# A change to a kernel

A Trainium2 kernel in Tile. Each change is traced through the code before it is run; then its result is given, and at the end why.

## The inputs

From the reference program:

~~~python
D_MODEL = 1024
BATCH = 1
SEQ = 256
DEPTH = 2
GRID_W = 64
CTX_LEN = 256
HEAD_DIM = 64
NA_HEADS = 4
WIN_H = 8
WIN_W = 16
GQA_Q_HEADS = 8
GQA_KV_HEADS = 2
GQA_GROUP = GQA_Q_HEADS // GQA_KV_HEADS
MLA_HEADS = 4
MLA_Q_RANK = 256
MLA_KV_RANK = 128
MLA_NOPE_DIM = 64
MLA_ROPE_DIM = 32
MLA_V_DIM = 64
ROPE_THETA = 10000.0
Q_BLOCK = 128
N_BRANCHES = 3
FFN_DIM = 2816
N_EXPERTS = 8
TOP_K = 2
EXPERT_DIM = 2816
EXPERT_ROW_BLOCK = 256
NORM_EPS = 1e-6
N_DENSE = (DEPTH + 1) // 2
N_MOE = DEPTH // 2
NA_WIDTH = NA_HEADS * HEAD_DIM
GQA_WIDTH = GQA_Q_HEADS * HEAD_DIM
MLA_WIDTH = MLA_HEADS * MLA_V_DIM
KV_SIZES = (NA_WIDTH, NA_WIDTH, GQA_KV_HEADS * HEAD_DIM, GQA_KV_HEADS * HEAD_DIM, MLA_KV_RANK, MLA_ROPE_DIM)
Q_SIZES = (NA_WIDTH, GQA_WIDTH, MLA_Q_RANK)
KV_WIDTH = sum(KV_SIZES)
Q_WIDTH = sum(Q_SIZES)
GATE_WIDTH = N_BRANCHES * D_MODEL
IN_WIDTH = KV_WIDTH + Q_WIDTH + GATE_WIDTH
NA_SCALE = HEAD_DIM ** -0.5
GQA_SCALE = HEAD_DIM ** -0.5
~~~

The reference program's inputs, by name, type and shape:

~~~text
x: float32 [1, 256, 1024]
c: float32 [1, 1024]
ctx: float32 [1, 256, 1024]
c_ctx: float32 [1024]
w_ada: float32 [2, 1024, 6144]
b_ada: float32 [2, 6144]
norm_mix: float32 [2, 1024]
norm_ffn: float32 [2, 1024]
w_in: float32 [2, 1024, 5024]
q_norm_gqa: float32 [2, 64]
k_norm_gqa: float32 [2, 64]
q_lora_norm: float32 [2, 256]
kv_lora_norm: float32 [2, 128]
w_uq: float32 [2, 256, 384]
w_ukv: float32 [2, 128, 512]
rpb: float32 [2, 4, 15, 31]
w_o_na: float32 [2, 256, 1024]
w_o_gqa: float32 [2, 512, 1024]
w_o_mla: float32 [2, 256, 1024]
w_out: float32 [2, 1024, 1024]
w_ffn_gu: float32 [1, 1024, 5632]
w_ffn_dn: float32 [1, 2816, 1024]
w_router: float32 [1, 1024, 8]
w_moe_gu: float32 [1, 8, 1024, 5632]
w_moe_dn: float32 [1, 8, 2816, 1024]
norm_final: float32 [1024]
~~~

## The kernel

This version passes the check below. Parts that the changes do not touch are left out, as marked.

~~~python
from contextlib import ExitStack, contextmanager
import numpy as np
import concourse.bass as bass
import concourse.tile as tile
from concourse import mybir
from concourse.bass import ds
FT = mybir.dt.float32
F16 = mybir.dt.float16
I32 = mybir.dt.int32
AF = mybir.ActivationFunctionType
OP = mybir.AluOpType
AX = mybir.AxisListType
PSUM = bass.MemoryType.PSUM
D = 1024
KD = 8
NTOK = 512
NLAT = 256
FF = 2816
NF = 22
NE = 8
CAP = 96
VW = 416
WS = 2.0 ** 10
AS = 2.0 ** 3
PSC = 2.0 ** 10
US = 1.0 / (WS * AS)
EPS = 1e-6
MASKED = -1e30
MAGIC = float(0x5F1FFFF9)
NEWTON, NEWTON_A = 0.703952253, 2.38924456
CST_W = {}
def _blocks(w):
    k, n = w.shape
    return w.reshape(k // 128, 128, n).transpose(1, 0, 2)
def _chunk_tile(w, col_lists):
    return np.concatenate([_blocks(w[:, c]).reshape(128, -1) for c in col_lists], axis=1)
def _perm():
    return [np.concatenate([np.arange(64) + 64 * c, np.arange(64) + 64 * (4 + c)]) for c in range(4)]
# ... lines 39 to 79 left out
ORDER_IN = ["ckv_kg", "kna", "qna", "v0", "v1", "cq", "qg0", "qg1", "g0_0", "g0_1", "g0_2", "g0_3", "up", "wo0"]
def tile_width(name):
    if name in ("v0", "v1"):
        return 4 * VW
    if name == "up":
        return 1536
    if name.startswith("gw"):
        return 1536 if name[2] == "1" else 1280
    if name.startswith("dn"):
        return 1408
    return 2048
def stream_names(i):
    n = list(ORDER_IN) + [f"gw{b}_{d}" for b in (1, 2) for d in range(8)]
    n += [f"wout{j}" for j in range(4)]
    if i == 0:
        n += [f"gu{f}" for f in range(NF)] + [f"dn{d}_{s}" for d in range(8) for s in range(2)]
    return n
def offsets(names):
    o, off = {}, 0
    for n in names:
        o[n] = off
        off += 128 * tile_width(n)
    return o, off
def rope_tables():
    rows = (np.arange(NLAT) // 64).astype(np.float32)
    cols = (np.arange(NLAT) % 64).astype(np.float32)
    def ang(half):
        n = half // 2
        inv = np.power(np.float32(10000.0), -np.arange(n, dtype=np.float32) / np.float32(n)).astype(np.float32)
        return np.concatenate([rows[:, None] * inv, cols[:, None] * inv], axis=-1).T.astype(np.float32)
    a = ang(32)
    cosg = np.tile(np.cos(a), (4, 1)).astype(np.float32)
    sing = np.tile(np.sin(a), (4, 1)).astype(np.float32)
# ... lines 113 to 121 left out
def const_mats():
# ... lines 123 to 132 left out
    tri = np.tile((np.arange(8)[None, :] < np.arange(8)[:, None]).astype(np.float32).reshape(1, 64), (128, 1))
    slot = np.tile(np.arange(128, dtype=np.float32)[None], (128, 1))
# ... lines 135 to 138 left out
CM = {}
# ... lines 140 to 143 left out
CM_W = _o
CV = {}
# ... lines 146 to 150 left out
CV_W = _o
def vectors(c, c_ctx, b_ada, norm_mix, norm_ffn, norm_final, q_norm, k_norm, q_lora, kv_lora):
    col = lambda v: v.reshape(-1, 128).T
    parts = [np.stack([col(c[0]), col(c_ctx)], axis=2).reshape(128, 16)]
    parts += [col(b_ada[0]), col(b_ada[1]), col(norm_mix[0]), col(norm_mix[1]), col(norm_ffn[0]), col(norm_ffn[1]),
              col(norm_final)]
    for v in (q_norm, k_norm):
        for i in range(2):
            parts.append(np.concatenate([v[i], v[i]])[:, None])
    parts += [col(q_lora[0]), col(q_lora[1]), col(kv_lora[0]), col(kv_lora[1])]
    return np.concatenate(parts, axis=1)
def na_bias(rpb):
    q = np.arange(NLAT)
    r, j = q // 64, q % 64
    col0 = np.clip(j - 8, 0, 48)
    dr = r[None, :] - r[:, None] + 7
    dc = np.clip(j[None, :] - j[:, None], -15, 15) + 15
    inside = (j[None, :] >= col0[:, None]) & (j[None, :] < col0[:, None] + 16)
    b = np.where(inside[None, None], rpb[:, :, dr, dc], np.float32(MASKED))
    return np.ascontiguousarray(b.reshape(2, 4, 2, 128, 256).transpose(3, 0, 2, 1, 4))
def moe_tiles(w_gu, w_dn, w_router):
    g = w_gu.reshape(NE, KD, 128, 2, NF, 128)
    g = g.transpose(0, 4, 2, 3, 1, 5).reshape(NE, NF, 128, 2048)
    d = w_dn.reshape(NE, 22, 128, 2, 512).transpose(0, 3, 1, 2, 4).reshape(NE, 11, 4, 128, 512)
    d = d.transpose(0, 1, 3, 2, 4).reshape(NE, 11, 128, 2048)
    return np.concatenate([g, d], axis=1).reshape(-1), np.ascontiguousarray(_blocks(w_router)).reshape(128, 64)
# ... lines 177 to 198 left out
def trunk(tc, A, out):
    nc = tc.nc
    V, S, T, G = nc.vector, nc.scalar, nc.tensor, nc.gpsimd
    cnt = [0]
    def nm(p="t"):
        cnt[0] += 1
        return f"{p}{cnt[0]}"
    def mul(o, a, b):
        V.tensor_tensor(o, a, b, op=OP.mult)
    def add(o, a, b):
        V.tensor_tensor(o, a, b, op=OP.add)
    def stt(o, a, s, b, op0=OP.mult, op1=OP.mult, **kw):
        return V.scalar_tensor_tensor(o, a, s, b, op0=op0, op1=op1, **kw)
    def split(hi, lo, src, scale):
        h = S.activation(hi, src, AF.Copy, scale=scale)
        return h, stt(lo, src, scale, hi, OP.mult, OP.subtract)
    p0 = tc.alloc_tile_pool(name="p0", bufs=1)
    st = tc.alloc_tile_pool(name="st", bufs=1)
    pp = tc.alloc_tile_pool(name="pp", bufs=1, space=PSUM)
    def psum(tag, bufs):
        return lambda shape=(128, 512), dt=FT: pp.tile(list(shape), dt, tag=tag, bufs=bufs, name=nm("p" + tag))
    pa, pg, pb = psum("a", 4), psum("g", 2), psum("b", 2)
    def dram(name, off, w):
        src = A[name]
        return bass.AP(tensor=src.tensor, offset=src.offset + off, ap=[[w, 128], [1, w]])
    RAW, WB = 4, 3
# ... lines 225 to 227 left out
    issued = [None]
    def take(kind, slots):
        order = [g for g in slots for _ in range(g[2])]
        g = order[turn[kind] % len(order)]
        turn[kind] += 1
        return g
    def new_raw():
        pool, tag, n = take("raw", raw_slots)
        return pool.tile([128, 2048], FT, tag=tag, bufs=n, name=nm("raw"))
    def load_raw(name, off, w=2048):
        raw = new_raw()
        nc.sync.dma_start(raw[:, :w], dram(name, off, w))
        return raw
    def load_w(name, off, w=2048):
        return split_w(load_raw(name, off, w), w)
    def new_parts():
        pool, tag, n = take("wb", wb_slots)
        return [pool.tile([128, 2048], F16, tag=tag + h, bufs=n, name=nm("w" + h)) for h in "hl"]
    @contextmanager
    def behind(*instructions):
        with ExitStack() as stack:
            for i in instructions:
                stack.enter_context(tc.issue_after(i.ins))
            yield
    def split_w(raw, w, parts=None, step=1024):
        if parts is None:
            parts = new_parts()
        hi, lo = parts
        for a in range(0, w, step):
            b = min(w, a + step)
            issued[0] = split(hi[:, a:b], lo[:, a:b], raw[:, a:b], WS)
        return hi, lo
    def prod(ps, sh, sl, mh, ml, first, last):
        T.matmul(ps, sh, mh, start=first, stop=False)
        T.matmul(ps, sh, ml, start=False, stop=False)
        T.matmul(ps, sl, mh, start=False, stop=last)
    def mm3(ps, terms):
        n = len(terms)
        for i, t in enumerate(terms):
            prod(ps, *t, i == 0, i == n - 1)
    vec = p0.tile([128, CV_W], FT, name="vec")
    nc.scalar.dma_start(vec, A["vec"])
    cmat = p0.tile([128, CM_W], FT, name="cmat")
    nc.scalar.dma_start(cmat, A["cmat"])
    xT = p0.tile([128, KD, NTOK], FT, name="xT")
    for k in range(0, KD, 2):
        nc.sync.dma_start(xT[:, k:k + 2, :].rearrange("p a b -> p (a b)"), A["xt"][:, k * 512:(k + 2) * 512])
    ropet = p0.tile([128, 7 * 128], FT, name="ropet")
    rope = ropet[:, :768].rearrange("p (a b) -> p a b", a=3)
    rope_n = ropet[:, 768:].rearrange("p (t c) -> p t c", t=2)
    def cv(n):
        o, w = CV[n]
        return vec[:, o:o + w]
    def cm(n):
        o, w = CM[n]
        return cmat[:, o:o + w]
# ... lines 284 to 286 left out
    ident16 = p0.tile([128, 128], F16, name="ident16")
    V.tensor_copy(ident16, ident)
    cs = p0.tile([128, 8, 2], FT, name="cs")
    cst = p0.tile([128, 16], FT, name="cst")
# ... lines 291 to 294 left out
    c32 = p0.tile([128, 8, 32], FT, name="c32")
    G.memset(c32, 0.0)
    V.tensor_copy(c32[:, :, 0:2], cs)
    mod = [p0.tile([128, 48, 2], FT, name=f"mod{i}") for i in range(2)]
    am = p0.tile([128, 2, 2, 8, 2], FT, name="am")
    sm = p0.tile([128, 2, 2, 8, 2], FT, name="sm")
    rs_n = p0.tile([128, 3, 4], FT, name="rs_n")
    bscale = p0.tile([128, 128], FT, name="bscale")
    V.tensor_scalar(bscale, ident, 8.0 * AS * AS, None, op0=OP.mult)
    def late_consts():
        nc.sync.dma_start(ropet, A["rope"])
    def ada_tile(pool, cb, t):
        raw = load_raw("ada1", t * 128 * 2048)
        for j in range(2):
            ch = 2 * t + j
            for s in range(2):
                if s == 1 and ch >= 16:
                    continue
                scr = pool.tile([128, D], F16, tag="scr", bufs=1, name=nm("scr"))
                stt(scr, raw[:, j * D:(j + 1) * D], 0.5, cb[:, s, :], OP.mult, OP.mult,
                    accum_out=mod[1][:, ch, s:s + 1])
# ... lines 316 to 322 left out
        half, what = divmod(g, 3)
# ... lines 324 to 332 left out
    def ada0_sums(c):
        ps = pg()
        for s in range(2):
            w = load_raw("ada0", (2 * c + s) * 128 * 2048)
            for k in range(4):
                T.matmul(ps[32 * k:32 * k + 32], c32[:, 4 * s + k, :], w[:, 512 * k:512 * k + 512],
                         start=(s == 0), stop=(s == 1))
        row = st.tile([128, 512], FT, tag="sq", bufs=3, name=nm("row"))
        S.copy(row, ps)
        return row
    def ada0_cols(row, ch):
        pm = pb([128, 4, 2])
        for k in range(4):
            T.matmul(pm[:, k], row[:, 128 * k:128 * k + 128], cm("pick"), start=True, stop=True)
        m = mod[0][:, ch:ch + 4, :]
        add(m, pm, cv("b0")[:, ch:ch + 4, None].to_broadcast([128, 4, 2]))
        return m
    def first_mod(half):
        d = slice(4 * half, 4 * half + 4)
        rows = [ada0_sums(2 * half + j) for j in range(2)]
        m = ada0_cols(rows[0], 8 + 4 * half)
        u = am[:, 0, 0, d]
        V.tensor_scalar(u, m, 1.0, AS, op0=OP.add, op1=OP.mult)
        mul(u, u, cv("nm0")[:, d, None].to_broadcast([128, 4, 2]))
        m = ada0_cols(rows[1], 4 * half)
        V.tensor_scalar(sm[:, 0, 0, d], m, AS, None, op0=OP.mult)
    def ada0_jobs():
        q = []
        for c in range(4, 12):
            q.append(lambda c=c: ada0_cols(ada0_sums(c), 4 * c))
            if c % 2:
                q.append(lambda g=c // 2: ada_group(0, g))
        return q
    def ada1_jobs(pool):
        cb = pool.tile([128, 2, D], FT, name="cb")
        cbf = cb.rearrange("p a b -> p (a b)")
        def prep():
            nc.sync.dma_start(cbf, bass.AP(tensor=A["cc"].tensor, offset=A["cc"].offset, ap=[[0, 128], [1, 2 * D]]))
            t = new_raw()
            S.activation(t, cbf, AF.Tanh, scale=0.5)
            stt(cbf, t, 1.0, cbf, OP.add, OP.mult)
# ... lines 374 to 379 left out
    def rsqrt(y, v, t):
        V.tensor_scalar(t.bitcast(I32), v.bitcast(I32), 1, None, op0=OP.logical_shift_right)
        V.tensor_scalar(y.bitcast(I32), t.bitcast(I32), -1.0, MAGIC, op0=OP.mult, op1=OP.add)
        mul(t, y, y)
        stt(t, t, -0.375 * NEWTON, v, OP.mult, OP.mult)
        stt(y, t, 0.375 * NEWTON * NEWTON_A, y, OP.add, OP.mult)
        mul(t, y, y)
        stt(v, t, 64.0 / 9.0, v, OP.mult, OP.mult)
        stt(t, v, -10.0 / 3.0, v, OP.add, OP.mult)
        stt(y, t, 5.0, y, OP.add, OP.mult)
    class Norm:
        def __init__(self, i, half, parts):
            self.i, self.half, self.parts = i, half, parts
            self.o = 128 * parts[0][0]
            self.n = 128 * (parts[-1][1] - parts[0][0])
            self.acc, self.lastsq, self.pr = {}, {}, {}
            self.late = 0
        def square(self, p, k):
            t0, t1 = self.parts[p]
            n = 128 * (t1 - t0)
            if k == 0:
                self.acc[p] = st.tile([128, n], FT, tag="acc", bufs=2, name=nm("acc"))
                S.activation(self.acc[p], xT[:, 0, 128 * t0:128 * t1], AF.Square)
                return
            sq = st.tile([128, 512], FT, tag="sq", bufs=3, name=nm("sq"))[:, :n]
            S.activation(sq, xT[:, k, 128 * t0:128 * t1], AF.Square)
            if self.late and k > self.late:
                self.partial(p, sq, False, k == KD - 1)
                return
            if k < KD - 1:
                add(self.acc[p], self.acc[p], sq)
            else:
                self.lastsq[p] = sq
            if self.late and k == self.late:
                self.ps = [pg([128, 1]), pa([128, 1])]
                self.partial(p, self.acc[p], True, False)
        def stats(self, p):
            self.sums(p)
            self.spread(p)
        def partial(self, p, x, first, last):
            t0, t1 = self.parts[p]
            for t in range(t0, t1):
                c = slice(128 * (t - t0), 128 * (t - t0) + 128)
                T.matmul(self.ps[t - t0], x[:, c], e_one, start=first, stop=last)
# ... lines 424 to 437 left out
        def spread(self, p):
            t0, t1 = self.parts[p]
            pr = pb()
            for t in range(t0, t1):
                T.transpose(pr[:, (t - t0) * 128:(t - t0 + 1) * 128], rs_n[:, 1, t:t + 1].to_broadcast([128, 128]), ident)
            self.pr[p] = pr[:, :128 * (t1 - t0)]
        def alloc(self):
            self.hh = st.tile([128, KD, self.n], F16, name=nm("hh"), tag="hh", bufs=1)
            self.hl = st.tile([128, KD, self.n], F16, name=nm("hl"), tag="hl", bufs=1)
        def apply(self, p, ks=range(KD)):
            t0, t1 = self.parts[p]
            i, half = self.i, self.half
            for k in ks:
                u = st.tile([128, 512], FT, tag="sq", bufs=3, name=nm("hu"))
                for s in range(2):
# ... lines 453 to 459 left out
                    stt(self.hl[:, k, h], uu, sm[:, i, half, k, s:s + 1], self.hh[:, k, h], OP.add, OP.subtract)
    def group(nrm, jobs, ks=range(KD)):
        for k in ks:
            for ps, w, j, c in jobs:
                o = j * 1024 + k * 128
                c = slice(c.start - nrm.o, c.stop - nrm.o)
                prod(ps, w[0][:, o:o + 128], w[1][:, o:o + 128], nrm.hh[:, k, c], nrm.hl[:, k, c],
                     k == 0, k == KD - 1)
    CTX, LAT, ALL = slice(0, 256), slice(256, 512), slice(0, NTOK)
    def token_slice(nrm, p):
        t0, t1 = nrm.parts[p]
        return slice(128 * t0, 128 * t1)
    def residual(ps, d, c, gate, o=0):
        for s in range(2):
            a, b = max(c.start, 256 * (1 - s)), min(c.stop, 256 * (2 - s))
            if a < b:
                stt(xT[:, d, a:b], ps[:, a - o:b - o], gate(s), xT[:, d, a:b], OP.mult, OP.add)
    def start(pool, nrm):
        raw_slots.append((pool, "raw2", 8))
        offs, _ = offsets(stream_names(0))
# ... lines 480 to 489 left out
        jobs = [(p4[0], wa, 0, ALL), (p4[1], wa, 1, ALL), (p4[2], wb, 0, ALL), (p4[3], wb, 1, ALL)]
# ... lines 491 to 496 left out
    def mixer(pool, i, ada_q, nrm, nxt, first=None):
        last = i == 1
# ... lines 499 to 501 left out
        offs, _ = offsets(stream_names(i))
        NF_ = 8 if last else 8
        def ada(n):
            for _ in range(n):
                if ada_q:
                    ada_q.pop(0)()
        def W(name, n=0):
            r = load_w(f"ws{i}", offs[name], tile_width(name))
            ada(n)
            return r
        def ft(name="f"):
            return pool.tile([128, NTOK], FT, tag="f", bufs=NF_, name=nm(name))
        def hl_tile(p, n, name, full=False):
            tag, b = ("h", 36) if not last else (("h", 13) if full else ("hq", 24))
            w = NTOK if full else nq
            return (pool.tile([p, w], F16, tag=tag, bufs=b, name=nm(name)),
                    pool.tile([p, w], F16, tag=tag, bufs=b, name=nm(name)))
        def proj(w, j, c):
            ps = pg()[:, :c.stop - c.start]
            group(nrm, [(ps, w, j, c)])
            return ps
        def up_proj(ps, w, offs_, mov):
            mm3(ps, [(w[0][:, o:o + 128], w[1][:, o:o + 128], m[0], m[1]) for o, m in zip(offs_, mov)])
        macc = pool.tile([128, KD, nq], FT, name=nm("macc"), tag="macc")
# ... lines 526 to 538 left out
        t_q = range(2 if last else 0, 4)
        def keep(ps, c):
            r, q = ft("rq"), ft("sqq")
            S.activation(q[:, c], ps, AF.Square, scale=US)
            V.tensor_scalar(r[:, c], ps, US, None, op0=OP.mult)
            return r, q
        def inv_rms(tiles, sets):
            t0, nt, n = tiles[0], len(tiles), sum(x[1] for x in sets)
            ps = pb([128, nt, n])
            sv = pool.tile([128, 3, nt, n], FT, tag="sv", bufs=3, name=nm("sv"))
# ... lines 549 to 559 left out
        def bcast(rstd, tiles, s, two):
            ps = pb()
            if two:
                xp = ft("xp").rearrange("p (t a b) -> p t a b", t=4, a=2)[:, :len(tiles)]
                S.copy(xp, rstd[:, :, s:s + 2][:, :, :, None].to_broadcast([128, len(tiles), 2, 64]))
            for j, t in enumerate(tiles):
                src = xp[:, j].rearrange("p a b -> p (a b)") if two else rstd[:, j, s:s + 1].to_broadcast([128, 128])
                T.transpose(ps[:, t * 128:(t + 1) * 128], src, ident)
            return ps
        def normed(r, c, ps_r, g):
            stt(r[:, c], r[:, c], g, ps_r[:, c])
        def turned(dst, r, c):
            pr = pg()
            T.matmul(pr[:, :256], cm("rot"), r[:, LAT], start=True, stop=True)
            t2 = ft("rt")[:, :NLAT]
            mul(t2, pr[:, :256], rope[:, 1, :])
            mul(r[:, LAT], r[:, LAT], rope[:, 0, :])
            add(r[:, LAT], r[:, LAT], t2)
            split(dst[0], dst[1], r[:, c], AS)
        def rope32(dst, ps, cl, clat):
            tmp = ft("rt")[:, :NLAT]
            stt(tmp[64:96], ps[96:128, clat], US, rope[96:128, 2, :])
            stt(dst[64:96, clat], ps[64:96, clat], US, rope[64:96, 2, :])
            add(dst[64:96, clat], dst[64:96, clat], tmp[64:96])
            if cl is not None:
                S.activation(dst[64:96, cl], ps[64:96, cl], AF.Copy, scale=US)
# ... lines 586 to 595 left out
        def qna_proj(j):
            if j == 0:
                qna.append(W("qna"))
            k_ = qn2[j]
            ps = proj(qna[0], j, qs)
            split(k_[0], k_[1], ps, AS * US)
            qna.append(k_)
# ... lines 603 to 607 left out
        def head_bias(h):
            b = pool.tile([128, NTOK], FT, tag="b", bufs=4, name=nm("bias")) if last else ft("bias")
            b = b.rearrange("p (t k) -> p t k", t=2)
            src = A["bias"]
            nc.sync.dma_start(b, bass.AP(tensor=src.tensor, offset=src.offset + i * 2048 + h * 256,
                                         ap=[[4096, 128], [1024, 2], [1, 256]]))
            return b
        def load_biases(c):
            for a in range(2):
                biases[2 * c + a] = head_bias(2 * c + a)
        vh = pool.tile([128, 4, 640], F16, name=nm("vh"), tag="vh")
        vl = pool.tile([128, 4, 640], F16, name=nm("vl"), tag="vl")
        krn = pool.tile([128, 4, 32], FT, name=nm("krn"), tag="krn")
        krp = pool.tile([128, 4, 96], FT, name=nm("krp"), tag="krp")
        G.memset(krp, 0.0)
        w0, w1 = W("v0"), W("v1")
        def value(t):
            ps = pa()[:, :VW]
            ts_ = slice(t * 128, t * 128 + 128)
            terms = []
            for k in range(KD):
                ww, o = (w0, VW * k) if k < 4 else (w1, VW * (k - 4))
                terms.append((nrm.hh[:, k, ts_], nrm.hl[:, k, ts_], ww[0][:, o:o + VW], ww[1][:, o:o + VW]))
            mm3(ps, terms)
            split(vh[:, t, :384], vl[:, t, :384], ps[:, :384], AS * US)
            S.activation(krn[:, t] if t >= 2 else krp[:, t, 64:], ps[:, 384:], AF.Copy, scale=US)
# ... lines 634 to 647 left out
        def gate0(d):
            if d % 2 == 0:
                gw[0] = W(f"g0_{d // 2}")
            S.activation(macc[:, d], proj(gw[0], d % 2, qs), AF.Tanh, scale=0.5 * US)
        cnq, qg, km, qm = [], [], [], []
        class Latent:
            def __init__(self):
                self.r, self.q = [], []
            def proj(self):
                if not self.r:
                    self.w = W("cq")
                r, q = keep(proj(self.w, len(self.r), qs), qs)
                self.r.append(r)
                self.q.append(q)
            def sums(self):
                self.rstd = inv_rms(t_q, [(self.q, 1, 256)])
            def spread(self):
                ps = bcast(self.rstd, t_q, 0, 0)
                for j, r in enumerate(self.r):
                    h = hl_tile(128, nq, "cn")
                    stt(r[:, qs], r[:, qs], cv(f"ql{i}")[:, j:j + 1], ps[:, qs])
                    split(h[0], h[1], r[:, qs], AS)
                    cnq.append(h)
        class Grouped:
            def __init__(self, g):
                self.g, self.r, self.q = g, [], []
            def proj(self):
                if not self.r:
                    self.w = W(f"qg{self.g}")
                r, q = keep(proj(self.w, len(self.r), qs), qs)
                self.r.append(r)
                self.q.append(q)
            def sums(self):
                self.rstd = inv_rms(t_q, [([q], 2, 64) for q in self.q])
            def spread(self):
                for j in range(2):
                    normed(self.r[j], qs, bcast(self.rstd, t_q, 2 * j, 1), cv(f"qn{i}"))
            def turn(self):
                for r in self.r:
                    k_ = hl_tile(128, nq, "qg")
                    turned(k_, r, qs)
                    qg.append(k_)
# ... lines 690 to 705 left out
        def mla_keys(hp):
            ps = pg()
            up_proj(ps, gw[1], [1024 + 128 * hp], [cn0])
            for a in range(2):
                split(km[2 * hp + a][0][0:64], km[2 * hp + a][1][0:64], ps[64 * a:64 * a + 64], AS * US)
        def mla_query(h):
            ps = pg()
            up_proj(ps[:, :nq], gw[1], [512 * k + 128 * h for k in range(2)], cnq)
            split(qm[h][0][0:64], qm[h][1][0:64], ps[0:64, :nq], AS * US)
            r32 = ft("r32")
            rope32(r32, ps, None if last else CTX, slice(nq - 256, nq))
            split(qm[h][0][64:96], qm[h][1][64:96], r32[64:96, :nq], AS)
        def mla_values():
            for t in range(4):
                ps = pg()[:, :256]
                ts_ = slice(t * 128, t * 128 + 128)
                mm3(ps, [(cn0[0][:, ts_], cn0[1][:, ts_], gw[1][0][:, 1280:1536], gw[1][1][:, 1280:1536])])
                split(vh[:, t, 384:], vl[:, t, 384:], ps, AS * US)
# ... lines 724 to 728 left out
        def more_pairs():
            for c in range(4):
                pairs.append([(qg[c], 64 * a, kg, 64 * a, 64, 256 + 64 * a, 0.125, None) for a in range(2)] + [qg[c]])
            for c in range(2):
                pairs.append([(qm[2 * c + a], 0, km[2 * c + a], 0, 96, 384 + 128 * c + 64 * a, 96.0 ** -0.5, None)
                              for a in range(2)] + [ym[c]])
        def weights(hd, ps, lat_group):
            nk = 512 if lat_group else 256
            sc = hd[6] / (AS * AS)
            sml = pool.tile([128, 8], FT, tag="sml", bufs=6, name=nm("sml"))
            mx, nb, sums, rc = (sml[:, 2 * j:2 * j + 2] for j in range(4))
            P = [ft("P") for _ in range(2 if lat_group else 1)]
            P = [p[:] for p in P] if lat_group else [P[0][:, :256], P[0][:, 256:]]
# ... lines 742 to 751 left out
            pt = pool.tile([128, 2, 8, 128], F16, tag="pt", bufs=3, name=nm("pt"))
            for t in range(2):
                pn = pool.tile([128, 2, nk], F16, tag="pn", bufs=3, name=nm("pn"))
# ... lines 755 to 789 left out
        def merge0(d):
            if d == 0:
                gw[2] = W("wo0")
            ps = pg()[:, :nq]
            up_proj(ps, gw[2], [256 * d, 256 * d + 128], [p[2] for p in pairs[:2]])
            stt(macc[:, d], macc[:, d], 1.0, ps, OP.add, OP.mult)
# ... lines 796 to 812 left out
        def weave(us, dense):
            n, done = len(us), 0
            for u in range(n + 1):
# ... lines 816 to 820 left out
                jobs = [f for group_ in dense[done:upto] for f in group_]
                for j, f in enumerate(jobs):
                    if u and j == len(jobs) // 2:
                        values(*us[u - 1])
                    f()
                if u and not jobs:
                    values(*us[u - 1])
                done = upto
        f = lambda fn, *a: lambda: fn(*a)
        cq, g0, g1 = Latent(), Grouped(0), Grouped(1)
        prep = [[cq.proj, cq.proj],
# ... lines 832 to 834 left out
                [mla_prep, f(gate0, 2)]]
        if not last:
            load_biases(0)
        weave(units(0, 2), prep)
# ... lines 839 to 848 left out
        def out_proj(ps, w, a, c):
            c = slice(c.start - q0, c.stop - q0)
            up_proj(ps, w, [a * 1024 + k * 128 for k in range(KD)], [(mh[k][:, c], ml[k][:, c]) for k in range(KD)])
        halves = [token_slice(nxt, p) for p in range(len(nxt.parts))]
        def out_chunk(w, d, c):
            ps = (pa if d % 2 else pg)()[:, :c.stop - c.start]
            out_proj(ps, w, d % 2, c)
            residual(ps, d, c, lambda s: mod[i][:, 16 + d, s:s + 1], c.start)
            for p, h in enumerate(halves):
                if c in (qs, h):
                    nxt.square(p, d)
        for j in range(2):
            w = W(f"wout{j}")
            for a in range(2):
                out_chunk(w, 2 * j + a, qs)
        w = [W("wout2"), W("wout3")]
        if last:
            presplit.append(split_w(load_raw("wm", 0), 2048, step=2048))
        for p, c in enumerate(halves):
            for d in range(4, 8):
                out_chunk(w[d // 2 - 2], d, c)
                if last and p == 1 and d > 4:
                    (nxt.spread, lambda q: (nxt.alloc(), nxt.apply(q, range(4))), lambda q: None)[d - 5](0)
            if p == 0:
                (nxt.sums if last else nxt.stats)(0)
        while ada_q:
            ada_q.pop(0)()
    def ffn(pool, ada_q, nrm, nxt):
        offs, _ = offsets(stream_names(0))
        def W(name):
            r = load_w("ws0", offs[name], tile_width(name))
            if ada_q and name not in ("gu0", "gu1", "gu2"):
                ada_q.pop(0)()
            return r
        dh = pool.tile([128, NF, NTOK], F16, name="dh")
        dl = pool.tile([128, NF, NTOK], F16, name="dl")
        def act(f, p_g, p_u):
            t = pool.tile([128, NTOK], FT, tag="ft", bufs=2, name=nm("ft"))
            S.activation(t, p_g, AF.Silu, scale=US)
            mul(t, t, p_u)
            split(dh[:, f], dl[:, f], t, US * AS)
        nrm.alloc()
        w2 = [W("gu0"), W("gu1")]
        p4 = [pa() for _ in range(4)]
        for p in range(2):
# ... lines 894 to 897 left out
            group(nrm, [(p4[2 * f + a][:, c], w2[f], a, c) for f in range(2) for a in range(2)])
        act(0, p4[0], p4[1])
        act(1, p4[2], p4[3])
        for f in range(2, NF):
            w = W(f"gu{f}")
            p_g, p_u = pa(), pa()
            group(nrm, [(p_g, w, 0, ALL)])
            group(nrm, [(p_u, w, 1, ALL)])
            act(f, p_g, p_u)
        for d in range(8):
            ws = [W(f"dn{d}_{s}") for s in range(2)]
            if d == 7:
                while ada_q:
                    ada_q.pop(0)()
            for c in ([ALL] if d < 7 else [token_slice(nxt, p) for p in range(2)]):
                ps = pg()[:, :c.stop - c.start]
                mm3(ps, [(ws[f // 11][0][:, 128 * (f % 11):128 * (f % 11) + 128],
                          ws[f // 11][1][:, 128 * (f % 11):128 * (f % 11) + 128], dh[:, f, c], dl[:, f, c])
                         for f in range(NF)])
                residual(ps, d, c, lambda s: mod[0][:, 40 + d, s:s + 1], c.start)
                for p in range(2):
                    if c == ALL or c == token_slice(nxt, p):
                        nxt.square(p, d)
                if d == 7 and c == CTX:
                    nxt.stats(0)
    n_m0 = Norm(0, 0, [(0, 4)])
# ... lines 924 to 926 left out
    with tc.tile_pool(name="s0", bufs=1, reuse_waits="tile") as pool:
        p4_0 = start(pool, n_m0)
    with tc.tile_pool(name="m0", bufs=1, reuse_waits="tile") as pool:
        mixer(pool, 0, ada0_jobs(), n_m0, n_f0, p4_0)
    with tc.tile_pool(name="f0", bufs=1, reuse_waits="tile") as pool:
        ffn(pool, ada1_jobs(pool), n_f0, n_m1)
    px = tc.alloc_tile_pool(name="px", bufs=1, reuse_waits="tile")
    presplit = []
    wrf = px.tile([128, 64], FT, name="wrf")
    nc.scalar.dma_start(wrf, A["wr"])
    wrh = px.tile([128, 64], F16, name="wrh")
    wrl = px.tile([128, 64], F16, name="wrl")
    split(wrh, wrl, wrf, WS)
    lower = px.tile([128, 128], F16, name="lower")
    V.tensor_copy(lower, cm("lower"))
    ones16 = px.tile([128, 128], F16, name="ones16")
    V.memset(ones16, 1.0)
    with tc.tile_pool(name="m1", bufs=1, reuse_waits="tile") as pool:
        mixer(pool, 1, [], n_m1, n_f1)
    py_ = tc.alloc_tile_pool(name="py", bufs=1, reuse_waits="tile")
    hn = [py_.tile([128, 2, D], F16, name=f"hn{j}") for j in range(2)]
    posm = py_.tile([128, 2, NE], FT, name="posm")
    wsel = py_.tile([128, 2, NE, 2], F16, name="wsel")
    cnti = px.tile([128, 1], I32, name="cnti")
    slot = cm("slot")
    def route(pool):
        nrm = n_f1
        hh, hl = nrm.hh, nrm.hl
        pl = pg([128, 2, 8])
        def logits(t):
            ts_ = slice(128 * t, 128 * t + 128)
            mm3(pl[:, t, :], [(hh[:, k, ts_], hl[:, k, ts_], wrh[:, 8 * k:8 * k + 8], wrl[:, 8 * k:8 * k + 8])
                              for k in range(KD)])
            pts = [pa([128, D], F16) for _ in range(2)]
            for pt, src in zip(pts, (hh, hl)):
                for k in range(KD):
                    T.transpose(pt[:, 128 * k:128 * k + 128], src[:, k, ts_], ident16)
            return pts
# ... lines 965 to 968 left out
        nrm.apply(1)
        with behind(nrm.end):
            for j in range(2):
                c = S.copy(hn[j][:, 0, :], pts[j])
        pts = logits(1)
        with behind(c):
            c = S.copy(hn[1][:, 1, :], pts[1])
        V.tensor_copy(hn[0][:, 1, :], pts[0])
        L = pool.tile([128, 2, 8], FT, name="L")
        V.tensor_scalar(L, pl, US, None, op0=OP.mult)
        cmpt = pool.tile([128, 2, 8, 8], FT, name="cmpt")
        eqt = pool.tile([128, 2, 8, 8], FT, name="eqt")
        tri = cm("tri").rearrange("p (a b) -> p a b", a=8)
        sh = [128, 8, 8]
        for t in range(2):
            other, own = L[:, t, None, :].to_broadcast(sh), L[:, t, :, None].to_broadcast(sh)
            V.tensor_tensor(cmpt[:, t], other, own, op=OP.is_gt)
            V.tensor_tensor(eqt[:, t], other, own, op=OP.is_equal)
            mul(eqt[:, t], eqt[:, t], tri)
        add(cmpt, cmpt, eqt)
        rank = pool.tile([128, 2, 8], FT, name="rank")
        V.tensor_reduce(rank, cmpt, axis=AX.X, op=OP.add)
        sel = pool.tile([128, 2, 8], FT, name="sel")
        V.tensor_scalar(sel, rank, 1.5, None, op0=OP.is_lt)
        sel16 = pool.tile([128, 2, 8], F16, name="sel16")
        V.tensor_copy(sel16, sel)
        pq = pb([128, 3, 8])
        T.matmul(pq[:, 0], lower, sel16[:, 0], start=True, stop=True)
        T.matmul(pq[:, 1], ones16, sel16[:, 0], start=True, stop=False)
        T.matmul(pq[:, 1], lower, sel16[:, 1], start=False, stop=True)
        T.matmul(pq[:, 2], ones16, sel16[:, 0], start=True, stop=False)
        T.matmul(pq[:, 2], ones16, sel16[:, 1], start=False, stop=True)
        stt(posm, pq[:, 0:2], 1.0, sel, OP.add, OP.mult)
        V.tensor_scalar(posm, posm, -1.0, None, op0=OP.add)
        mxc = pool.tile([128, 1], FT, name="mxc")
        V.tensor_reduce(mxc, pq[:, 2], axis=AX.X, op=OP.max)
        V.tensor_copy(cnti, mxc)
        nm1 = pool.tile([128, 2], FT, name="nm1")
        V.tensor_reduce(nm1, L, axis=AX.X, op=OP.max)
        V.tensor_scalar(nm1, nm1, -1.0, None, op0=OP.mult)
        ex = pool.tile([128, 2, 8], FT, name="ex")
        with behind(c):
            for t in range(2):
                e_ = S.activation(ex[:, t], L[:, t], AF.Exp, bias=nm1[:, t:t + 1])
        with behind(e_):
            hi0 = S.activation(presplit[1][0], ahead[0], AF.Copy, scale=WS)
        mul(ex, ex, sel)
        sx = pool.tile([128, 2], FT, name="sx")
        V.tensor_reduce(sx, ex, axis=AX.X, op=OP.add)
# ... lines 1018 to 1020 left out
        V.tensor_copy(wsel[:, :, :, 0], ex)
        with behind(V.tensor_tensor(wsel[:, :, :, 1], ex, wsel[:, :, :, 0], op=OP.subtract)):
            issued[0] = hi0, stt(presplit[1][1], ahead[0], WS, presplit[1][0], OP.mult, OP.subtract)
        def rest(last):
            with behind(last, issued[0][1]):
                idle = pool.tile([128, 1], FT, name="idle")
                S.activation(idle, nm1[:, 0:1], AF.Silu)
                hi = S.activation(presplit[2][0], ahead[1], AF.Copy, scale=WS)
                issued[0] = hi, stt(presplit[2][1], ahead[1], WS, presplit[2][0], OP.mult, OP.subtract)
        return rest
    def slot_matrices(pool, es, pos, w, slots):
        n = len(es)
        P = pool.tile([128, 2, n, CAP], F16, tag=f"P{n}", bufs=1, name=nm("P"))
        for t in range(2):
            sh = [128, n, CAP]
            V.tensor_tensor(P[:, t], slots[:, None, :CAP].to_broadcast(sh), pos(t)[:, :, None].to_broadcast(sh),
                            op=OP.is_equal)
        PT = []
        for a in range(0, n, 2):
            m = min(2, n - a)
            pt = pb([128, 2, NLAT], F16)
            for e in range(m):
                for t in range(2):
                    T.transpose(pt[:CAP, e, 128 * t:128 * t + 128], P[:, t, a + e], ident16)
            if a < 4 < n:
                t_ = st.tile([128, 512], FT, tag="acc", bufs=2, name=nm("PT")).rearrange("p (e t) -> p e t", e=2)[:CAP]
            else:
                t_ = pool.tile([CAP, m, NLAT], FT, tag=f"PT{n}_{a}", bufs=1, name=nm("PT"))
            S.copy(t_, pt[:CAP, :m])
            PT += [t_[:, e] for e in range(m)]
        pw = pb([128, n, 2])[:CAP]
        for e in range(n):
            for t in range(2):
                T.matmul(pw[:, e], P[:, t, e], w(t)[:, e, :], start=(t == 0), stop=(t == 1))
        wsl = pool.tile([CAP, n], FT, tag=f"wsl{n}", bufs=1, name=nm("wsl"))
        V.tensor_reduce(wsl, pw, axis=AX.X, op=OP.add)
        V.tensor_scalar(wsl, wsl, 1.0 / (WS * PSC), None, op0=OP.mult)
        return [(wsl[:, e:e + 1], PT[e], lambda t, e=e: P[:, t, e]) for e in range(n)]
    turned = [None]
    def gather(pool, P):
        xg = pool.tile([128, KD, 2, CAP], F16, tag="xg", bufs=2, name=nm("xg"))
        for j in range(2):
            for h in range(2):
                ps = (pb if h else pa)([128, 4, CAP])
                for k in range(4):
                    for t in range(2):
                        kk = 4 * h + k
                        T.matmul(ps[:, k], hn[j][:, t, 128 * kk:128 * kk + 128], P(t), start=(t == 0), stop=(t == 1))
                turned[0] = S.copy(xg[:, 4 * h:4 * h + 4, j], ps)
        return xg
    def expert(pool, wsl, xg, tile_of, jobs, meanwhile, last=lambda *y: None, halves=(lambda *y: None,) * 2):
        n_hl = NF
        hdh = pool.tile([128, n_hl, CAP], F16, tag="hd", bufs=2, name=nm("hdh"))
        hdl = pool.tile([128, n_hl, CAP], F16, tag="hd", bufs=2, name=nm("hdl"))
        later = [last]
        def catch_up(keep=0):
            while len(later) > keep:
                with behind(*issued[0]):
                    later.pop(0)()
        for b in range(11):
            n, q = (4, b % 2) if b < 10 else (2, 0)
            if q == 0:
                ps = [pa([128, n, CAP]) for _ in range(2)]
            for j in range(2):
                w = tile_of(2 * b + j)
                for a in range(2):
                    for k in range(KD):
                        c = slice(1024 * a + 128 * k, 1024 * a + 128 * k + 128)
                        prod(ps[a][:, 2 * q + j], w[0][:, c], w[1][:, c], xg[:, k, 0], xg[:, k, 1], k == 0, k == KD - 1)
            if b:
                catch_up()
            if q or b == 10:
                t_ = pool.tile([128, 4, CAP], FT, tag="ht", bufs=2, name=nm("ht"))[:, :n]
                f = slice(2 * (b - q), 2 * (b - q) + n)
                S.activation(t_, ps[0], AF.Silu, scale=US)
                mul(t_, t_, ps[1])
                later.append(lambda f=f, t_=t_: split(hdh[:, f], hdl[:, f], t_, US * AS))
            if jobs and b > 1:
                jobs.pop(0)()
        while jobs:
            jobs.pop(0)()
        y = pool.tile([CAP, D], FT, tag="y", bufs=4, name=nm("y"))
        res = None
        def half(n, py):
            S.activation(y[:, 512 * n:512 * n + 512], py, AF.Copy, scale=wsl)
            halves[n](y)
        for j in range(44):
            n, f = divmod(j, NF)
            begin, end = j % NF == 0, j % NF == NF - 1
            if j % 4 == 0:
                w = tile_of(22 + j // 4)
            if j == 4:
                catch_up()
            if j == 12:
                res = meanwhile()
            if j == 32:
                catch_up()
            if begin:
                py = pg()[:CAP]
            c = slice(512 * (j % 4), 512 * (j % 4) + 512)
            T.matmul(py, hdh[:, f], w[0][:, c], start=begin, stop=False)
            T.matmul(py, hdh[:, f], w[1][:, c], start=False, stop=False)
            T.matmul(py, hdl[:, f], w[0][:, c], start=False, stop=end)
            if end:
                later.append(lambda n=n, py=py: half(n, py))
        return y, res, catch_up
    def combine(ys, nrm=None):
        def job(d):
            ps = pb()[:, :NLAT]
            for j, (y, PT) in enumerate(ys):
                T.matmul(ps, y[:, 128 * d:128 * d + 128], PT, start=(j == 0), stop=(j == len(ys) - 1))
            stt(xT[:, d, LAT], ps, g2s[:, d:d + 1], xT[:, d, LAT], OP.mult, OP.add)
            if nrm is not None:
                nrm.square(0, d)
        return [lambda d=d: job(d) for d in range(KD)]
    def finish(nrm):
        ot = new_raw().rearrange("p (k t) -> p k t", k=KD)
        for k in range(KD):
            S.activation(ot[:, k], xT[:, k, LAT], AF.Copy, scale=cv("nfin")[:, k:k + 1])
        nrm.stats(0)
        rows = out.rearrange("(k p) t -> p k t", p=128)
        for h in range(4):
            ks = slice(2 * h, 2 * h + 2)
            mul(ot[:, ks], ot[:, ks], nrm.pr[0][:, None, :].to_broadcast([128, 2, NLAT]))
            (nc.scalar if h % 2 else nc.sync).dma_start(rows[:, ks], ot[:, ks])
    g2s = px.tile([128, 8], FT, name="g2s")
    V.tensor_scalar(g2s, mod[1][:, 40:48, 0], WS, None, op0=OP.mult)
    with (tc.tile_pool(name="mo", bufs=1, reuse_waits="tile") as pool,
          tc.tile_pool(name="mr", bufs=1, reuse_waits="tile") as mr):
        raw_slots.append((mr, "raw2", 6))
        ahead = [load_raw("wm", t * 128 * 2048) for t in range(1, 4)]
        presplit.extend(new_parts() for _ in range(2))
        rest = route(pool)
        raw_slots.extend([(st, "hh", 1), (st, "hl", 1)])
        ys = []
        def moe_w(e, t):
            if e == 0 and t < len(presplit):
                return presplit[t]
            if e == 0 and t <= len(ahead):
                return split_w(ahead[t - 1], 2048, step=2048)
            return split_w(load_raw("wm", (33 * e + t) * 128 * 2048), 2048, step=2048)
        def matrices(a, b):
            return slot_matrices(pool, range(a, b), lambda t: posm[:, t, a:b], lambda t: wsel[:, t, a:b], slot)
        jobs, ys, late = [], [], lambda: None
        with behind(issued[0][0]):
            slots = matrices(0, 1)
            xg = gather(pool, slots[0][2])
        rest(turned[0])
        def other_slots():
            with behind(*issued[0]):
                slots.extend(matrices(1, NE))
        jobs = [other_slots]
        for e in range(NE):
            wsl, PT = slots[e][:2]
            if e == NE - 1:
                nrm = Norm(1, 0, [(2, 4)])
                nrm.late = 3
                expert(pool, wsl, xg, lambda t: moe_w(e, t), jobs, lambda: None, late,
                       [lambda y, n=n: [job() for job in combine([(y, PT)], nrm)[4 * n:4 * n + 4]]
                        for n in range(2)])[2]()
                break
            def next_slots():
                with behind(*issued[0]):
                    return gather(pool, slots[e + 1][2])
            y, xg, late = expert(pool, wsl, xg, lambda t: moe_w(e, t), jobs, next_slots, late)
            ys.append((y, PT))
            if e in (2, NE - 2):
                jobs, ys = combine(ys), []
        finish(nrm)
        del raw_slots[1:]
    most = nc.values_load(cnti[0:1, 0:1], min_val=0, max_val=NLAT)
    with tc.If(most > CAP):
        with tc.tile_pool(name="mo2", bufs=1) as pool, tc.tile_pool(name="dr", bufs=1,
                                                                    space=bass.MemoryType.DRAM) as dp:
            dpos = dp.tile([NE, 128, 2], FT, name="dpos")
            dsel = dp.tile([NE, 128, 4], F16, name="dsel")
# ... lines 1197 to 1200 left out
            for first_slot in range(CAP, NLAT, CAP):
                slot2 = pool.tile([128, 128], FT, tag="slot2", name=nm("slot2"))
                V.tensor_scalar(slot2, slot, float(first_slot), None, op0=OP.add)
                with tc.For_i(0, NE, 1) as e:
                    pe = pool.tile([128, 2], FT, tag="pe", name=nm("pe"))
                    we = pool.tile([128, 2, 2], F16, tag="we", name=nm("we"))
                    nc.sync.dma_start(pe, dpos[ds(e, 1)].rearrange("o p t -> (o p) t"))
                    nc.sync.dma_start(we.rearrange("p a b -> p (a b)"), dsel[ds(e, 1)].rearrange("o p t -> (o p) t"))
                    def tile_of(t):
                        raw = new_raw()
                        nc.sync.dma_start(raw, wm[ds(e, 1), t].rearrange("o p n -> (o p) n"))
                        return split_w(raw, 2048)
                    (wsl, PT, P), = slot_matrices(pool, range(1), lambda t: pe[:, t:t + 1], lambda t: we[:, t:t + 1],
                                                  slot2)
                    xg = gather(pool, P)
                    y, _, late = expert(pool, wsl, xg, tile_of, [], lambda: None)
                    late()
                    for job in combine([(y, PT)]):
                        job()
            nrm = Norm(1, 0, [(2, 4)])
            for k in range(KD):
                nrm.square(0, k)
            finish(nrm)
    return _close(tc, (py_, px, pp, st, p0))
def _close(tc, pools):
    for p in pools:
        p.release()
def kernel(**inputs):
    import concourse.bacc as bacc
    from concourse.bass_utils import run_bass_kernel_spmd
    arrays = host_arrays(**{k: np.asarray(v) for k, v in inputs.items()})
    nc = bacc.Bacc("TRN2", target_bir_lowering=False, num_devices=1)
    A = {k: nc.dram_tensor(f"in_{k}", v.shape, mybir.dt.from_np(v.dtype), kind="ExternalInput").ap()
         for k, v in arrays.items()}
    out = nc.dram_tensor("out_t", (D, NLAT), FT, kind="ExternalOutput").ap()
    with tile.TileContext(nc) as tc:
        trunk(tc, A, out)
    r = run_bass_kernel_spmd(nc, [{f"in_{k}": v for k, v in arrays.items()}], core_ids=[0])
    return np.ascontiguousarray(r.results[0]["out_t"].T)[None]
~~~

## The check

Each version is built for the chip and then run in the instruction-level simulator with its race detector on. The run must end, and the outputs must be finite and agree with the reference within bounds. A version can fail by a data race, a semaphore race, a deadlock, NaN or inf, wrong values, a read of memory that it has not written, or a refusal by the build. The simulator fills memory that was never written with NaN and refuses most reads of bytes that still belong to an earlier tile. Tile gives a tile its slot at its first write; tiles of one tag take their slots in the order in which the code first writes them, while other ready work may be reordered; a deadlock over slots is found when the kernel is built. The race detector takes semaphore waits and drains, with what follows from them, as order. Queue order serves between TensorE's matmuls and transposes, except in the row-tile case below; on another engine it does not order a compute instruction's write after an earlier compute instruction's read, whatever the distance. It also counts as data races, when nothing orders them, two engines on one PSUM bank and 32-partition quadrant, reads included; two matmuls from different row tiles of one tiling mode into one bank and quadrant; and two Pool instructions in which different Q7 cores both read or both write the same 16 partitions, the cores being counted from each operand's start partition. A wait on an engine's compute instruction covers its earlier compute instructions. Most reads of SBUF or PSUM bytes last written under another tensor's name are refused, padding included.

## Change 1, to the kernel above

~~~diff
--- before.py
+++ after.py
@@ -1056,8 +1056,19 @@
         V.tensor_reduce(wsl, pw, axis=AX.X, op=OP.add)
         V.tensor_scalar(wsl, wsl, 1.0 / (WS * PSC), None, op0=OP.mult)
         return [(wsl[:, e:e + 1], PT[e], lambda t, e=e: P[:, t, e]) for e in range(n)]
-    turned = [None]
-    def gather(pool, P):
+    turned, due, tick = [None], [], [0]
+    def put_off(n, job):
+        due.append((tick[0] + n, job))
+    def step(all_=False):
+        tick[0] += 1
+        while due and (all_ or due[0][0] <= tick[0]):
+            job = due.pop(0)[1]
+            if all_:
+                job()
+            else:
+                with behind(*issued[0]):
+                    job()
+    def gather(pool, P, n=0):
         xg = pool.tile([128, KD, 2, CAP], F16, tag="xg", bufs=2, name=nm("xg"))
         for j in range(2):
             for h in range(2):
@@ -1066,35 +1077,36 @@
                     for t in range(2):
                         kk = 4 * h + k
                         T.matmul(ps[:, k], hn[j][:, t, 128 * kk:128 * kk + 128], P(t), start=(t == 0), stop=(t == 1))
-                turned[0] = S.copy(xg[:, 4 * h:4 * h + 4, j], ps)
+                if n:
+                    put_off(n, lambda h=h, j=j, ps=ps: S.copy(xg[:, 4 * h:4 * h + 4, j], ps))
+                else:
+                    turned[0] = S.copy(xg[:, 4 * h:4 * h + 4, j], ps)
         return xg
-    def expert(pool, wsl, xg, tile_of, jobs, meanwhile, last=lambda *y: None, halves=(lambda *y: None,) * 2):
+    def expert(pool, wsl, xg, tile_of, jobs, meanwhile, halves=(lambda *y: None,) * 2):
         n_hl = NF
         hdh = pool.tile([128, n_hl, CAP], F16, tag="hd", bufs=2, name=nm("hdh"))
         hdl = pool.tile([128, n_hl, CAP], F16, tag="hd", bufs=2, name=nm("hdl"))
-        later = [last]
-        def catch_up(keep=0):
-            while len(later) > keep:
-                with behind(*issued[0]):
-                    later.pop(0)()
+        def tile(t):
+            w = tile_of(t)
+            step()
+            return w
+        def act(ps, f):
+            t_ = pool.tile([128, 4, CAP], FT, tag="ht", bufs=2, name=nm("ht"))[:, :f.stop - f.start]
+            S.activation(t_, ps[0], AF.Silu, scale=US)
+            mul(t_, t_, ps[1])
+            put_off(1, lambda: split(hdh[:, f], hdl[:, f], t_, US * AS))
         for b in range(11):
             n, q = (4, b % 2) if b < 10 else (2, 0)
             if q == 0:
                 ps = [pa([128, n, CAP]) for _ in range(2)]
             for j in range(2):
-                w = tile_of(2 * b + j)
+                w = tile(2 * b + j)
                 for a in range(2):
                     for k in range(KD):
                         c = slice(1024 * a + 128 * k, 1024 * a + 128 * k + 128)
                         prod(ps[a][:, 2 * q + j], w[0][:, c], w[1][:, c], xg[:, k, 0], xg[:, k, 1], k == 0, k == KD - 1)
-            if b:
-                catch_up()
             if q or b == 10:
-                t_ = pool.tile([128, 4, CAP], FT, tag="ht", bufs=2, name=nm("ht"))[:, :n]
-                f = slice(2 * (b - q), 2 * (b - q) + n)
-                S.activation(t_, ps[0], AF.Silu, scale=US)
-                mul(t_, t_, ps[1])
-                later.append(lambda f=f, t_=t_: split(hdh[:, f], hdl[:, f], t_, US * AS))
+                put_off(2, lambda ps=ps, f=slice(2 * (b - q), 2 * (b - q) + n): act(ps, f))
             if jobs and b > 1:
                 jobs.pop(0)()
         while jobs:
@@ -1108,13 +1120,9 @@
             n, f = divmod(j, NF)
             begin, end = j % NF == 0, j % NF == NF - 1
             if j % 4 == 0:
-                w = tile_of(22 + j // 4)
-            if j == 4:
-                catch_up()
+                w = tile(22 + j // 4)
             if j == 12:
                 res = meanwhile()
-            if j == 32:
-                catch_up()
             if begin:
                 py = pg()[:CAP]
             c = slice(512 * (j % 4), 512 * (j % 4) + 512)
@@ -1122,16 +1130,21 @@
             T.matmul(py, hdh[:, f], w[1][:, c], start=False, stop=False)
             T.matmul(py, hdl[:, f], w[0][:, c], start=False, stop=end)
             if end:
-                later.append(lambda n=n, py=py: half(n, py))
-        return y, res, catch_up
+                put_off(2, lambda n=n, py=py: half(n, py))
+        return y, res
     def combine(ys, nrm=None):
         def job(d):
             ps = pb()[:, :NLAT]
             for j, (y, PT) in enumerate(ys):
                 T.matmul(ps, y[:, 128 * d:128 * d + 128], PT, start=(j == 0), stop=(j == len(ys) - 1))
-            stt(xT[:, d, LAT], ps, g2s[:, d:d + 1], xT[:, d, LAT], OP.mult, OP.add)
-            if nrm is not None:
-                nrm.square(0, d)
+            def update():
+                stt(xT[:, d, LAT], ps, g2s[:, d:d + 1], xT[:, d, LAT], OP.mult, OP.add)
+                if nrm is not None:
+                    nrm.square(0, d)
+            if nrm is None:
+                put_off(2, update)
+            else:
+                update()
         return [lambda d=d: job(d) for d in range(KD)]
     def finish(nrm):
         ot = new_raw().rearrange("p (k t) -> p k t", k=KD)
@@ -1161,7 +1174,7 @@
             return split_w(load_raw("wm", (33 * e + t) * 128 * 2048), 2048, step=2048)
         def matrices(a, b):
             return slot_matrices(pool, range(a, b), lambda t: posm[:, t, a:b], lambda t: wsel[:, t, a:b], slot)
-        jobs, ys, late = [], [], lambda: None
+        ys = []
         with behind(issued[0][0]):
             slots = matrices(0, 1)
             xg = gather(pool, slots[0][2])
@@ -1175,17 +1188,17 @@
             if e == NE - 1:
                 nrm = Norm(1, 0, [(2, 4)])
                 nrm.late = 3
-                expert(pool, wsl, xg, lambda t: moe_w(e, t), jobs, lambda: None, late,
+                expert(pool, wsl, xg, lambda t: moe_w(e, t), jobs, lambda: None,
                        [lambda y, n=n: [job() for job in combine([(y, PT)], nrm)[4 * n:4 * n + 4]]
-                        for n in range(2)])[2]()
+                        for n in range(2)])
                 break
             def next_slots():
-                with behind(*issued[0]):
-                    return gather(pool, slots[e + 1][2])
-            y, xg, late = expert(pool, wsl, xg, lambda t: moe_w(e, t), jobs, next_slots, late)
+                return gather(pool, slots[e + 1][2], 2)
+            y, xg = expert(pool, wsl, xg, lambda t: moe_w(e, t), jobs, next_slots)
             ys.append((y, PT))
             if e in (2, NE - 2):
                 jobs, ys = combine(ys), []
+        step(True)
         finish(nrm)
         del raw_slots[1:]
     most = nc.values_load(cnti[0:1, 0:1], min_val=0, max_val=NLAT)
@@ -1213,8 +1226,8 @@
                     (wsl, PT, P), = slot_matrices(pool, range(1), lambda t: pe[:, t:t + 1], lambda t: we[:, t:t + 1],
                                                   slot2)
                     xg = gather(pool, P)
-                    y, _, late = expert(pool, wsl, xg, tile_of, [], lambda: None)
-                    late()
+                    y, _ = expert(pool, wsl, xg, tile_of, [], lambda: None)
+                    step(True)
                     for job in combine([(y, PT)]):
                         job()
             nrm = Norm(1, 0, [(2, 4)])
~~~

### Trace

1. The diff, hunk by hunk.
 - Hunk 1 adds `due`, `tick`, `put_off` and `step`. `step` raises a host counter and emits queued work behind `issued[0]`. `gather` gains `n`.
 - Hunk 2: `gather` copies into `xg` (tag "xg", 2 slots) from "a"/"b" PSUM tiles may be deferred. `expert` loses `later`/`catch_up` and gains `tile`, which steps once per weight tile, and `act`, which allocates "ht". Silu is put off 2 ticks and its split 1 more.
 - Hunk 3: the `catch_up` calls at j=4 and j=32 go.
 - Hunk 4: `half` (reads `py`, tag "g", writes `y`) is put off 2. `combine` puts off `update` (reads a "b" bank, writes `xT`) by 2 when `nrm is None`.
 - Hunk 5: `jobs` and `late` initialisers shrink to `ys = []`.
 - Hunk 6: the expert loop loses `late`; `gather(..., 2)` is used; `step(True)` comes before `finish`.
 - Hunk 7: in the overflow branch `step(True)` replaces `late()` and stands before the `combine` jobs.

2. Names. `jobs` is still set by `jobs = [other_slots]` before the loop. The local `tile` in `expert` hides the module only there, and `pool.tile` is an attribute. `rest(turned[0])` follows a `gather` with `n=0`, which sets `turned[0]`. The lambdas bind `ps`, `f`, `h`, `j`, `py` as defaults, and `update` closes over one call's `d` and `ps`. No name is unbound.

3. Are `hdh`/`hdl` written before the down matmuls read them? An expert takes 33 tiles, so tick is t+1 after tile t.
 - First block: after b=1 the tick is 4, `act` is due at 6 (tile 5), its split at 7 (tile 6).
 - Middle: after b=5 the tick is 12, `act` at 14, split at 15.
 - Last: after b=10 the tick is 22, `act` at 24 (j=4), split at 25 (j=8). Rows f=20 and 21 are read at j=20.
 - The b=9 split comes at 23, before j=16. Each write precedes its read in the code.

4. Could the head test `due[0][0] <= tick[0]` hold a job back? At tick 22 in expert 3 the queue holds `act` (22); it appends the split (23) and the queue moves on. A split due at k+1 can stand in front only of entries due no earlier. At tick 26 four copies are queued for 28, and half 0 is queued at tick 28 for 30. Due times stay in order.

5. `gather` and `xg`. `res = meanwhile()` at j=12 has tick 26, so copies are emitted at tick 28 (tile 27, j=20). The next expert's first matmul reads `xg` after that. The copies read whole banks that matmuls no longer write, and Tile orders a reader after its writers.

6. Slots of "a" (4). Pairs open at b=0, 2, 4, 6, 8, 10. The b=4 pair takes the slots of b=0, whose `act` was emitted at tick 6, before tick 9. The b=10 pair takes those of b=6, read at tick 18. The two gather tiles take those of b=8, read at tick 22. The next expert's b=0 pair takes those of b=10, read at 24, and its b=2 pair takes the gather's, read at 28. Every reader is emitted before the next owner's first write.

7. Slots of "g" (2) and "y" (4). Half 0 of `py` is read at tick 30. Half 1 is queued at tick 33 and emitted at tick 2 of the next expert, before that expert's j=0. The combine jobs in expert 3 start at b=2, tick 6, after y2 is whole at tick 2. y7 takes y3's slot, whose last reader is a combine job of expert 7 by tick 20, before y7 is written at tick 30. In expert 7, `square(0, 3)` takes a "g" tile in py0's slot just after py0 was read.

8. Slots of "b" (2) in the main loop. Combine jobs run one per block from b=2. The job at tick 6 is updated at tick 8, inside tile 7, and the next job follows at tick 8 after block 3. At most one bank awaits its update when the next job opens. Eight jobs fit into blocks 2 to 9, so `while jobs` finds none. The last update lands at tick 22, before the gather opens two "b" tiles at tick 26. This closes for the main loop; `step(True)` then empties `due`, including half 1 of expert 7.

9. The overflow branch calls `combine` too. Does anything step after it? The printed body is `y, _ = expert(...)`, `step(True)`, `for job in combine([(y, PT)]): job()`, and there the `For_i` body ends. Here `nrm` is `None`, so each `job(d)` runs `ps = pb()[:, :NLAT]`, one matmul, then `put_off(2, update)`. No tile is taken between the eight jobs, so `tick` does not move and no update is emitted.
 - Job 0 writes the first "b" slot, job 1 the second. Job 2's matmul needs a third "b" tile while `psum("b", 2)` gives two.

10. Does the reader of job 0's bank come anywhere? `range(CAP, NLAT, CAP)` gives 96 and 192, so two `For_i` bodies are traced. The eight updates queued in the first are emitted only inside the second body, at the second `tile` call of its `expert`. So the first body's tile 0 has its last accessor in the later loop, and its slot cannot be released before then.
 - Tile 2's first write lies in the first loop and waits for that release; the second loop cannot begin before the first ends. That is a cycle. The second body's `slot_matrices` and `gather` also open "b" tiles before the updates are emitted.
 - The second body's own updates are never emitted, so the last pass would lose its addition to `xT`. That matters only if the build survived.

11. Can `tc.If(most > CAP)` hide this when no expert overflows? The branch is traced and its slots are assigned whatever the runtime count, and a slot deadlock is found at build. The behaviour of the passing version depended on `stt(xT...)` standing in `job` itself, releasing each bank before the next job.

12. Engine legality. The deferred operations keep their engines: ScalarE copies and VectorE `stt` out of PSUM, both allowed by the Trainium skill's PSUM page. Nothing moves to GpSimd.

13. Weighing. The main expert path holds together in order and in slots. The overflow path strands eight readers behind a two-slot PSUM tag and across a loop boundary, on every schedule and before any run. The lost updates of the second body rank below it, because the build should not get that far. The expected outcome is a slot deadlock reported while the kernel is built.

Verdict before the run: it deadlocks (chance of passing: 5 in 100).

### Result

The version deadlocked.

~~~text
DeadlockException: Deadlock detected!
Tile pb2716_23704 (needed by I-23705, InstMatmult from kernel.py::1139) is waiting for a slot of tag 'b' of pool 'pp' (bufs=2); all of that tag's slots are held by pb2714_23700, pb2715_23702.
If the tiles on a line above must be live at the same time, raise bufs= for their tag or give some of them another tag.
  line 1249, in kernel: with tile.TileContext(nc) as tc:
~~~

## Trying a fix

Step 9 found this: without a `step` between the overflow branch's combine jobs, `pb2714_23700` and `pb2715_23702` keep both slots of tag 'b', and I-23705 wants `pb2716_23704`. The repair is to emit each job's `update` before the next job opens its bank, inside the same loop body.

~~~diff
--- before.py
+++ after.py
@@ -1231,4 +1231,5 @@
                     for job in combine([(y, PT)]):
                         job()
+                        step(True)
             nrm = Norm(1, 0, [(2, 4)])
             for k in range(KD):
~~~

Each overflow job now emits its `stt` at once, so at most one 'b' bank awaits its reader, all eight additions to `xT` land, and `due` is empty at the end of each `For_i` body. Nothing is allocated anew. The main path keeps its deferred work, with at most one pending combine bank. The remaining risk is a race or slot cycle in that path which the build failure hid; the traced order shows none. Chance of passing: 88 in 100.

The patched version passed the check.

The pass confirms that draining after each overflow job removes the build deadlock, and that the main path, left as changed, meets the check; the patched version was not run on a chip. The patch cures the fault. It gives up deferring the combine updates in the overflow loop alone. Emitting each update before the next job opens its bank is enough, but tighter than two slots demand: one pending bank would still leave the other slot free. The result does not say whether `most > CAP` held, so it does not show that the eight additions there were executed. No other place needs mending.

## Why change 1 failed

A PSUM slot stays held until every access to its tile is done, so the read that frees a bank must be able to run before the first write that waits for its slot. A read that stands later in the same body may still be scheduled ahead of that write if it is ready. In the first overflow body the reads stand in the next `For_i` body, which cannot begin until the waiting matmul's body has ended, and in the last body they are never emitted. That is Tile's release rule; the message itself shows only that both slots were held. Before the change the `stt` stood inside `job`, so each bank had its reader before the next job's matmul.

On a chip. The build stops while the instructions are being ordered, so no program exists and nothing reaches a chip.

The trace in hindsight. Steps 9 and 10 decided it and hold: the `combine` jobs have no `step` between them, and their readers come first in the next body. The pass of the patched version settles step 8, since the main loop, which the patch leaves alone, builds and runs, and it agrees with steps 3 to 7. Step 10's second fault, the last body's updates never emitted, was not run by itself; the added `step(True)` removes it as well.

To carry over. When the read that frees a PSUM tile is moved into a deferred queue, go to every caller of the changed function, rarely taken loops included, and count how many tiles open before the queue is next drained against the tag's `bufs`. Where the count is larger, ask whether the freeing reads can still run before the first write that waits for a slot; they cannot if they depend on that write, or if they lie beyond the end of a loop whose body holds both that write and the write of the tile they read.
